# A change to a kernel

A Trainium2 kernel in raw Bass. Each change is traced through the code before it is run; then its result is given, and at the end why.

## The inputs

From the reference program:

~~~python
D_MODEL = 1024
BATCH = 1
SEQ = 512
DEPTH = 1
DEC_BATCH = 8
DEC_SEQ = 1
PAST_LEN = 2048
PAGE_SIZE = 128
HEAD_DIM = 64
N_HEADS = 8
N_KV_HEADS = 2
GROUP = N_HEADS // N_KV_HEADS
ATTN_WIDTH = N_HEADS * HEAD_DIM
KV_WIDTH = N_KV_HEADS * HEAD_DIM
POOL_WIDTH = D_MODEL - ATTN_WIDTH
POOL_WINDOWS = (2, 4, 8, 16)
POOL_GROUP = POOL_WIDTH // len(POOL_WINDOWS)
POOL_BUF = max(POOL_WINDOWS) - 1
IN_WIDTH = ATTN_WIDTH + 2 * KV_WIDTH + POOL_WIDTH
WINDOW = 128
ATTN_BLOCK = 128
N_BUCKETS = 32
MAX_EXACT = 16
REL_MAX_DIST = 128
N_EXPERTS = 32
TOP_K = 4
D_FF = D_MODEL
SWIGLU_LIMIT = 7.0
SWIGLU_ALPHA = 1.702
MOE_BLOCK = 128
EPS = 1e-6
NEG_INF = -1e30
kernel_name = "hybrid_swa_pool_moe_adaln_step"
_drawn_inputs = setup_inputs
def setup_inputs(seed: int = 0) -> dict:
    key = jax.random.key(seed)
    ks = jax.random.split(key, 26)
    def nrm(k, shape, scale):
        return jax.random.normal(k, shape, jnp.float32) * scale
    W_BUF = min(WINDOW, PAST_LEN)
    D = D_MODEL
    return {
        'x_prompt': nrm(ks[0], (BATCH, SEQ, D), 1.0),
        'x_sample': nrm(ks[1], (DEC_BATCH, DEC_SEQ, D), 1.0),
        'cache_k': nrm(ks[2], (DEPTH, DEC_BATCH, W_BUF, N_KV_HEADS, HEAD_DIM), 1.0),
        'cache_v': nrm(ks[3], (DEPTH, DEC_BATCH, W_BUF, N_KV_HEADS, HEAD_DIM), 1.0),
        'state_pool': nrm(ks[4], (DEPTH, DEC_BATCH, POOL_BUF, POOL_WIDTH), 1.0),
        'c_prompt': nrm(ks[5], (BATCH, D), 1.0),
        'c_sample': nrm(ks[6], (DEC_BATCH, D), 1.0),
        'rel_bias': nrm(ks[7], (N_BUCKETS, N_HEADS), 0.5),
        'norm_mix': 1.0 + nrm(ks[8], (DEPTH, D), 0.1),
        'w_ada': nrm(ks[9], (DEPTH, D, 6 * D), D ** -0.5),
        'b_ada': nrm(ks[10], (DEPTH, 6 * D), 0.02),
        'w_in': nrm(ks[11], (DEPTH, D, IN_WIDTH), D ** -0.5),
        'q_norm': 1.0 + nrm(ks[12], (DEPTH, HEAD_DIM), 0.1),
        'k_norm': 1.0 + nrm(ks[13], (DEPTH, HEAD_DIM), 0.1),
        'sinks': nrm(ks[14], (DEPTH, N_HEADS), 1.0),
        'w_pool': nrm(ks[15], (DEPTH, len(POOL_WINDOWS), POOL_GROUP, POOL_GROUP), POOL_GROUP ** -0.5),
        'pool_scale': 0.5 + nrm(ks[16], (DEPTH, POOL_WIDTH), 0.1),
        'w_out': nrm(ks[17], (DEPTH, D, D), D ** -0.5),
        'norm_ffn': 1.0 + nrm(ks[18], (DEPTH, D), 0.1),
        'w_router': nrm(ks[19], (DEPTH, D, N_EXPERTS), D ** -0.5),
        'b_router': nrm(ks[20], (DEPTH, N_EXPERTS), 0.01),
        'w1': nrm(ks[21], (DEPTH, N_EXPERTS, D, 2 * D_FF), D ** -0.5),
        'b1': nrm(ks[22], (DEPTH, N_EXPERTS, 2 * D_FF), 0.01),
        'w2': nrm(ks[23], (DEPTH, N_EXPERTS, D_FF, D), D_FF ** -0.5),
        'b2': nrm(ks[24], (DEPTH, N_EXPERTS, D), 0.01),
    }
def setup_inputs(seed=0):
    import zlib
    import numpy as np
    out = dict(_drawn_inputs(seed))
    spreads = {}
    factors = {'b1': 8.0, 'b2': 8.0}
    for name, (base, spread) in spreads.items():
        noise = np.random.default_rng([zlib.crc32(name.encode()), seed]).standard_normal(out[name].shape)
        drawn = base * np.exp(spread * noise) if base else spread * noise
        out[name] = __import__('jax').numpy.asarray(drawn.astype(out[name].dtype))
    for name, factor in factors.items():
        out[name] = (out[name] * factor).astype(out[name].dtype)
    return out
~~~

## The kernel

This version passes the check below. Parts that the changes do not touch are left out, as marked.

~~~python
from contextlib import ExitStack
import numpy as np
import concourse.bass as bass
from concourse import mybir
from concourse.alu_op_type import AluOpType as ALU
ACT = mybir.ActivationFunctionType
AX_X = mybir.AxisListType.X
F32, F32R, BF16, I32, U32 = (mybir.dt.float32, mybir.dt.float32r, mybir.dt.bfloat16, mybir.dt.int32,
                             mybir.dt.uint32)
P = 128
D = 1024
SEQ, NS = 512, 8
# ... lines 13 to 18 left out
NE, TOPK, DFF = 32, 4, 1024
LIMIT, ALPHA, EPS, NEG = 7.0, 1.702, 1e-6, -1e30
TP = SEQ // P
# ... lines 22 to 30 left out
ORDER = "CCBBCBDDADDBBCCDADCBDDADCBCBCBDD"
PINNED = 2
SPLIT = "AB"
CAP = {"A": 256, "B": 128, "C": 64, "D": 32}
ROWS_PER = {"A": 1, "B": 1, "C": 2, "D": 4}
HALVES = {"A": 4, "B": 2, "C": 1, "D": 1}
# ... lines 37 to 50 left out
BB = counted([2 if c == "A" else 1 for c in ORDER])
GATHERED = [16 * sum(2 if c == "A" else 1 for c in ORDER[p % 2:p + 1:2]) for p in range(NE)]
def pe_order():
    units = []
    for p in range(NE + 1):
        up = [(p, u) for u in range(W1_UNITS)] if p < NE else []
        down = [(p - 1, u) for u in range(W1_UNITS, UNITS)] if p else []
        cut = 4 if p < NE and ORDER[p] == "A" else W1_UNITS
# ... lines 59 to 65 left out
for after, unit in zip(FREED, LOADS[RING:]):
# ... lines 67 to 71 left out
def unit_dmas(p, u):
    return 2 if u < W1_UNITS and ORDER[p] == "A" else 1
# ... lines 74 to 303 left out
def head(nc, m):
# ... lines 305 to 454 left out
    def load_unit(sp, e, p, u):
# ... lines 456 to 463 left out
        elif ORDER[p] == "A":
# ... lines 465 to 474 left out
    with nc.Block() as block:
# ... lines 476 to 712 left out
        def _(act):
# ... lines 714 to 718 left out
            def norm_x(t):
# ... lines 720 to 729 left out
                nc.scalar.activation(m.rstd[0:R, t:t + 1], m.ssq[0:R, t:t + 1], ACT.Sqrt, scale=1.0 / D,
                                     bias=m.eps[0:R, :]).then_inc(s.rms_ready, 1)
                act.wait_ge(s.rstd_ready, t + 1)
                nc.scalar.activation(m.xn[0:R, t % 2, :], m.xs[0:R, t, :], ACT.Copy,
                                     scale=m.rstd[0:R, t:t + 1]).then_inc(s.xn_ready, 1)
# ... lines 735 to 762 left out
            for t in range(TT):
# ... lines 764 to 768 left out
                if t:
                    act.wait_ge(s.hss_ready, t)
                nc.scalar.activation(m.sq[0:R, 0:512], zq[0:R, :], ACT.Square).then_inc(s.sq_ready, 1)
                nc.scalar.activation(m.sq[0:R, 512:640], zk[0:R, 0:KVW], ACT.Square).then_inc(s.sq_ready, 1)
                nc.scalar.copy(m.vt[0:R, t, :], zk[0:R, KVW:2 * KVW]).then_inc(s.vt_ready, 1)
                act.wait_ge(s.hss_ready, t + 1)
                if t:
                    act.wait_ge(s.qk_ready, t)
                nc.scalar.activation(m.hrs[0:R, :], m.hss[0:R, :], ACT.Sqrt, scale=1.0 / HD,
                                     bias=m.eps[0:R, :]).then_inc(s.hrms_ready, 1)
                if t:
                    take_qT(t - 1)
            take_qT(TP)
            for g in range(4):
                act.wait_ge(s.u_ready, g + 1)
                if not g:
                    act.wait_ge(s.pad_ready, 3)
                nc.scalar.copy(m.U[:, g, BUF:], bank[4 + g][:]).then_inc(s.U_ready, 1)
            def exps(t, heads):
                if not heads[0]:
                    act.wait_ge(s.sm_ready, t + 1)
                    if t:
                        act.wait_ge(s.o_ready, t)
                c0 = 0 if t else P
                for h in heads:
                    row = m.Pb[t % 2][:, h, c0:]
                    e = nc.scalar.activation(row, row, ACT.Exp, bias=m.negm[:, h:h + 1], accum_out=m.den[:, h:h + 1])
                    if h % 2:
                        e.then_inc(s.p_ready, 1)
                if heads[-1] == NH - 1:
                    nc.scalar.activation(m.esink[:], m.esink[:], ACT.Exp).then_inc(s.e_ready, 1)
            def take_PT(t, pairs):
                for j in pairs:
                    act.wait_ge(s.pt_tr, 4 * t + j + 1)
                    if 4 * t + j >= 2:
                        act.wait_ge(s.pv_done, 4 * t + j - 1)
                    if t:
                        nc.scalar.copy(m.PT[:, j % 2, :], bank[j % 2][:]).then_inc(s.pt_ev, 1)
                    else:
                        nc.scalar.copy(m.PT[:, j % 2, :].rearrange("p (a b n) -> p a b n", a=2, b=2)[:, :, 1, :],
                                       bank[j % 2][:].rearrange("p (a b n) -> p a b n", a=2, b=2)[:, :, 1, :]
                                       ).then_inc(s.pt_ev, 1)
            def take_attn(t):
                act.wait_ge(s.at_tr, t + 1)
                nc.scalar.copy(m.mixT[:, 0:4, tok(t)],
# ... lines 814 to 822 stand in the diff
                if t < TP - 1:
                    exps(t + 1, range(4 if t else 0, NH))
                act.wait_ge(s.pm_ready, t + 1)
                nc.scalar.activation(m.mixT[:, 4 + t, 0:SEQ], bank[4][:], ACT.Copy,
                                     scale=m.vecsT[:, 8 + t:9 + t]).then_inc(s.pm_done, 1)
            take_attn(TP - 1)
            act.wait_ge(s.pms_ready, 1)
            for g in range(4):
                nc.scalar.activation(m.mixT[:, 4 + g, SEQ:TOK], bank[2][:, g * NS:(g + 1) * NS], ACT.Copy,
                                     scale=m.vecsT[:, 8 + g:9 + g]).then_inc(s.pms_done, 1)
            def squares(t):
                R, n = ROWS[t], TURN.index(t)
                act.wait_ge(s.x1_ready, n + 1)
                if n:
                    act.wait_ge(s.ss2_ready, n)
                nc.scalar.activation(m.junk[0:R, :], m.xs[0:R, t, :], ACT.Square,
                                     accum_out=m.ss2[0:R, t:t + 1]).then_inc(s.ss2_ready, 1)
                act.wait_ge(s.ss2_ready, n + 1)
                nc.scalar.activation(m.rs2[0:R, t:t + 1], m.ss2[0:R, t:t + 1], ACT.Sqrt, scale=1.0 / D,
                                     bias=m.eps[0:R, :]).then_inc(s.rms2_ready, 1)
            def take_h2T(t):
                n = TURN.index(t)
                for half in range(2):
                    act.wait_ge(s.h2_tr, 2 * n + half + 1)
                    if n and not half:
                        act.wait_ge(s.rt_ready, n)
                    nc.scalar.copy(m.h2T[:, 4 * half:4 * half + 4, 0:ROWS[t]],
                                   bank[half][:].rearrange("p (k n) -> p k n", k=4)[:, :, 0:ROWS[t]]
                                   ).then_inc(s.h2T_ready, 1)
            def store_rows(t):
                n = TURN.index(t)
                act.wait_ge(s.h2_ready, n + 1)
                act.dma_start(m.h2d[tok(t), :], m.h2[0:ROWS[t], n % 2, :]).then_inc(h2_free[n % 2], 16)
                act.dma_start(y_rows(o, t), m.xs[0:ROWS[t], t, :]).then_inc(m.x1_last, 16)
            def gate_exps(t):
                R = ROWS[t]
                act.wait_ge(s.gate_in, TURN.index(t) + 1)
                nc.scalar.activation(m.ge[0:R, t, :], m.logits[0:R, t, :], ACT.Exp, bias=m.gmax[0:R, t:t + 1])
                nc.scalar.activation(m.v8[0:R, t, 0:TOPK], m.v8[0:R, t, 0:TOPK], ACT.Exp, bias=m.gmax[0:R, t:t + 1],
                                     accum_out=m.gsum[0:R, t:t + 1]).then_inc(s.gate_exp, 1)
            warmed = [0]
            def table(function):
                if warmed[0]:
                    act.wait_ge(s.warm, warmed[0])
                warmed[0] += 1
# ... lines 868 to 1173 left out
        def _(pe):
# ... lines 1175 to 1249 left out
                    mm(bank[6][0:64, 0:P + 1], m.rel64[:].rearrange("p b h -> p (b h)"), m.oh_s[:], start=True,
                       stop=True).then_inc(s.bias64_tr, 1)
                    pe.wait_ge(s.bias64_ready, 1)
                if t == TP:
                    pe.wait_ge(s.h_ready, KC + 1)
                if t == TP:
                    pe.wait_ge(s.mr_ready, 4)
                    for k in range(KC):
                        for g in range(4):
                            last = mm(bank[3][32 * g:32 * g + R, 0:320], m.hT[:, k, tok(t)],
                                      m.w_in[:, k, 320 * g:320 * g + 320], start=(k == 0), stop=(k == KC - 1))
                    last.then_inc(s.z_ready, 1)
                    turn_qk(t - 1)
                    continue
                if t >= 2:
                    pe.wait_ge(s.qk_ready, t - 1)
                    pe.wait_ge(s.vt_ready, t - 1)
                for k in range(KC):
                    if not t:
                        if not k % 2:
                            bias_line(k)
                            bias_line(k + 1)
                        pe.wait_ge(win_in[k // 2], 16)
                        pe.wait_ge(s.h_ready, k + 1)
                    mm(bank[b][0:R, :], m.hT[:, k, tok(t)], m.w_in[:, k, 0:512], start=(k == 0), stop=(k == KC - 1))
                    last = mm(bank[b + 1][0:R, 0:256], m.hT[:, k, tok(t)], m.w_in[:, k, 512:768], start=(k == 0),
                              stop=(k == KC - 1))
                last.then_inc(s.z_ready, 1)
                if t:
                    turn_qk(t - 1)
            for g in range(4):
                if not g % 2:
                    pe.wait_ge(s.vt_ready, 3 + g // 2)
                    pe.wait_ge(s.qk_ready, 3 + g // 2)
                for k in range(KC):
                    last = mm(bank[4 + g][:], m.w_in[:, k, 768 + g * P:768 + (g + 1) * P], m.hT[:, k, 0:SEQ],
                              start=(k == 0), stop=(k == KC - 1))
                last.then_inc(s.u_ready, 1)
            turn_qk(TP)
            pe.wait_ge(s.us_rows, 2)
            for g in range(4):
                last = tr(bank[3][:, g * NS:(g + 1) * NS], m.uslast[:, g * P:(g + 1) * P], m.ident[0:NS, 0:NS])
            last.then_inc(s.us_tr, 1)
            pe.wait_ge(s.qT_ready, TT)
            pe.wait_ge(s.small_in, 12 * 16)
# ... lines 1295 to 1305 stand in the diff
                        pe.wait_ge(s.U_ready, j + 1)
                    if not j and t >= 2:
                        pe.wait_ge(s.pm_done, t - 1)
                    if j == 3 and t >= 2:
                        pe.wait_ge(s.mr_ready, 2 * t + 2)
                    g, odd = j // 2, j % 2
                    half = slice(64 * odd, 64 * odd + 64)
                    for a in range(2):
                        last = mm(bank[4 + j][:, a * 256 + c0:a * 256 + 256], m.qT[half, 2 * g + a, tok(t)],
                                  m.kT[half, g, t * P - P + c0:t * P + P], start=True, stop=True)
                    last.then_inc(s.sc_ready, 1)
            def turn_P(t, j):
                pe.wait_ge(s.p_ready, 4 * t + j + 1)
                if 4 * t + j >= 2:
                    pe.wait_ge(s.pt_ev, 4 * t + j - 1)
                else:
                    pe.wait_ge(s.spT_ready, 1)
                    pe.wait_ge(s.kT_ready, TT)
                for a in range(2):
                    for kb in range(0 if t else 1, 2):
                        last = tr(bank[j % 2][:, (2 * a + kb) * P:(2 * a + kb + 1) * P],
                                  m.Pb[t % 2][:, 2 * j + a, kb * P:(kb + 1) * P], m.ident[:])
                last.then_inc(s.pt_tr, 1)
            def values(t, j):
                pe.wait_ge(s.pt_ev, 4 * t + j + 1)
                if not j:
                    if t:
                        pe.wait_ge(s.at_ev, t)
                    else:
                        pe.wait_ge(s.Us_ready, 1)
                for a in range(2):
                    h = 2 * j + a
                    g = h // GROUP
                    for kb in range(0 if t else 1, 2):
                        last = mm(bank[3][:, h * HD:(h + 1) * HD], m.PT[:, j % 2, (2 * a + kb) * P:(2 * a + kb + 1) * P],
                                  m.vt[:, t - 1 + kb, g * HD:(g + 1) * HD], start=(kb == (0 if t else 1)),
                                  stop=(kb == 1))
                last.then_inc(s.pv_done, 1)
            def turn_attn(t):
                pe.wait_ge(s.attn_ready, t + 1)
                for c in range(4):
                    last = tr(bank[3][:, c * P:(c + 1) * P], m.attn[:, c * P:(c + 1) * P], m.ident[:])
                last.then_inc(s.at_tr, 1)
# ... lines 1349 to 1362 stand in the diff
                turn_P(t, 2)
                values(t, 1)
                turn_P(t, 3)
                ada(4 * t + 10)
                pe.wait_ge(s.pooled, t + 1)
                pe.wait_ge(s.sc_used, 4 * min(t + 2, TP))
                if t:
                    pe.wait_ge(s.pm_done, t)
                mm(bank[4][:], m.w_pool[:, t, :], m.dT[:], start=True, stop=True).then_inc(s.pm_ready, 1)
                values(t, 2)
                ada(4 * t + 11)
                values(t, 3)
            turn_attn(TP - 1)
            pe.wait_ge(s.newkv_in, 32)
            pe.wait_ge(s.sc_used, 4 * TP)
            pe.wait_ge(s.pt_ev, 4 * TP)
            for half in range(2):
                for b in range(4):
                    last = tr(bank[(6, 1)[half]][:, b * P:(b + 1) * P], m.Kc[:, 4 * half + b, :], m.ident[:])
                last.then_inc(s.kc_tr, 1)
            for g in range(4):
                last = tr(bank[0][0:BUF, g * P:(g + 1) * P], m.U[:, g, SEQ:SEQ + BUF], m.ident[:])
            last.then_inc(s.ur_tr, 1)
            pe.wait_ge(s.wout_in, 64)
            pe.wait_ge(s.pm_done, 4)
            pe.wait_ge(s.at_ev, TP)
            def sample_scores():
                pe.wait_ge(s.dTs_ready, 4)
                pe.wait_ge(s.mr_ready, CHUNKS)
                for g in range(4):
                    last = mm(bank[2][:, g * NS:(g + 1) * NS], m.w_pool[:, g, :], m.dTs[:, g, :], start=True, stop=True)
                last.then_inc(s.pms_ready, 1)
                pe.wait_ge(s.kcT_ready, 2)
                pe.wait_ge(s.qs_ready, NH)
                pe.wait_ge(s.ur_ready, 1)
                for b in range(NS):
                    for g in range(NKV):
                        c = (b * NKV + g) * GROUP
                        last = mm(bank[1 - g][:, c:c + GROUP], m.KcT[64 * g:64 * g + 64, b, :], m.qsT[64 * g:64 * g + 64, g, b, :],
                                  start=True, stop=True)
                last.then_inc(s.s_sc, 1)
            def sample_values():
                pe.wait_ge(s.s_pts, 1)
                for b in range(NS):
                    for g in range(NKV):
# ... lines 1408 to 1498 left out
def experts(nc, m):
# ... lines 1500 to 1511 left out
    bias_used, out_ev, scat_done = sem("b12_used"), sem("out_ev"), sem("scat_done")
# ... lines 1513 to 1516 left out
    sample_step, sample_ready, scat_sample, scaled = (sem(n) for n in ("sample_step", "sample_ready", "scat_sample",
# ... lines 1518 to 1528 left out
    def blocks(c):
        return 2 if c == "A" else 1
# ... lines 1531 to 1538 left out
    def gate_up(c, h):
        if c == "A":
# ... lines 1541 to 1547 left out
    def out_banks(c, b):
        if c == "A" and b:
# ... lines 1550 to 1562 left out
    def act_place(c, h):
        if c == "A":
# ... lines 1565 to 1569 left out
    with nc.Block() as block:
        @block.sync
        def _(sp):
# ... lines 1573 to 1600 left out
            sp.wait_ge(unit_used, extra * UNITS + ALL_USED)
            sp.wait_ge(scat_sample, extra * 16 + 16 * BB[NE])
            sp.dma_start(m.yfs[:], by_64(m.sums)).then_inc(sums_in, 16)
            sp.wait_ge(f_ready, 1)
            sp.wait_ge(scat_done, extra * 16 + 16 * BB[NE])
            sp.dma_start(by_64(y_rows(o, TP)), m.yfs[:]).then_inc(f_out, 16)
            sp.wait_ge(f_out, 16)
        @block.gpsimd
        def _(gp):
            limit = {n: gp.to_reg(TOK * n - 1) for n in (1, 2, 4)}
            y_limit = {n: gp.to_reg(SEQ * n - 1) for n in (1, 2, 4)}
            sums_limit = {n: gp.to_reg(NS * n - 1) for n in (1, 2, 4)}
            def load_bias(e, buf):
                gp.dma_start(m.bt[buf], m.bd[ds(e), :, :].rearrange("e r c -> (e r) c")).then_inc(bias_in[buf], 16)
            def bias(p):
                if p < NE:
                    if p >= BIAS_BUFS:
                        gp.wait_ge(bias_used, p - BIAS_BUFS + 1)
                    load_bias(experts_of[p], p % BIAS_BUFS)
            def copy_columns(e, buf):
                gp.tensor_copy(m.pcol[:, buf, :], m.posm[:, ds(e), :].rearrange("p e t -> p (e t)")).then_inc(pc_ready, 1)
                gp.tensor_copy(m.pb[:, buf].rearrange("p t w -> p (t w)"),
                               m.found[:, ds(e), :, :].rearrange("p e t w -> p (e t w)")).then_inc(pc_ready, 1)
            def pick(p, e):
                if p >= 4:
                    gp.wait_ge(i_done, p - 2)
                copy_columns(e, p % 4)
            def pick_static(p):
                if p < NE:
                    experts_of[p] = gp.value_load(m.eid[0:1, p:p + 1], min_val=0, max_val=NE - 1)
                    pick(p, experts_of[p])
            def gather(p):
                if p >= NE:
                    return
                n = ROWS_PER[ORDER[p]]
                gp.wait_ge(idx_ready, p + 1)
                if p >= 2:
                    gp.wait_ge(tx_tr, HB[p - 1])
                for b in range(blocks(ORDER[p])):
                    gp.indirect_dma_start(m.xg[p % 2][:, b, 0:D // n], None, h2d_of[n],
                                          bass.IndirectOffsetOnAxis(ap=m.slot_tok[:, p % 6, b:b + 1], axis=0),
                                          bounds_check=limit[n], oob_is_err=False).then_inc(xg_in[p % 2], 16)
            def scatter_samples(p):
                n = ROWS_PER[ORDER[p]]
                gp.wait_ge(sample_ready, p + 1)
# ... lines 1646 to 1653 stand in the diff
                                          compute_op=ALU.add).then_inc(scat_sample, 16)
            def scatter(p):
                n = ROWS_PER[ORDER[p]]
# ... lines 1657 to 1664 stand in the diff
                    gp.indirect_dma_start(y_of[n],
                                          bass.IndirectOffsetOnAxis(ap=m.slot_tok[:, p % 6, b:b + 1], axis=0),
                                          scaled_rows(p, b), None, bounds_check=y_limit[n], oob_is_err=False,
                                          compute_op=ALU.add).then_inc(scat_done, 16)
            experts_of = [0] * NE
            bias(0)
            gp.wait_ge(xg_init, 1)
            gather(0)
            gp.wait_ge(gates_ready, 1)
            experts_of[1] = 1
            pick(1, 1)
            gp.wait_ge(xg_init, 2)
            gather(1)
            bias(1)
            gp.wait_ge(eid_ready, 1)
            for p in range(2, 4):
                pick_static(p)
            gp.wait_ge(xg_init, 3)
# ... lines 1683 to 1692 stand in the diff
                e = gp.value_load(m.eid[0:1, ds(x + NE)], min_val=0, max_val=NE - 1)
                gp.wait_ge(bias_used, x + NE)
                gp.sem_inc(gathers, 1)
                load_bias(e, 0)
                gp.wait_ge(i_done, x + (NE + 1))
                gp.tensor_copy(m.bcol[:], m.base[:, ds(x)]).then_inc(pc_ready, 1)
                copy_columns(e, 0)
                gp.wait_ge(idx_ready, x + (NE + 1))
                gp.wait_ge(tx_tr, x * 2 + HB[NE])
                gp.sem_inc(gathers, 1)
                gp.indirect_dma_start(m.xg[0][:, 0, :], None, m.h2d,
                                      bass.IndirectOffsetOnAxis(ap=m.slot_tok[:, 0, 0:1], axis=0),
                                      bounds_check=limit[1], oob_is_err=False).then_inc(xg_in[0], 16)
                gp.wait_ge(out_ev, x + (BB[NE] + 1))
                gp.wait_ge(scat_sample, x * 16 + 16 * BB[NE])
                gp.sem_inc(stores, 1)
                gp.indirect_dma_start(m.sums, bass.IndirectOffsetOnAxis(ap=m.slot_sample[:, 0, 0:1], axis=0),
                                      m.ost[:], None, bounds_check=sums_limit[1], oob_is_err=False,
                                      compute_op=ALU.add).then_inc(scat_sample, 16)
                gp.wait_ge(scaled, x + (BB[NE] + 1))
                gp.wait_ge(scat_done, x * 16 + 16 * BB[NE])
                gp.sem_inc(stores, 1)
                gp.indirect_dma_start(y, bass.IndirectOffsetOnAxis(ap=m.slot_tok[:, 0, 0:1], axis=0),
                                      m.ost[:], None, bounds_check=y_limit[1], oob_is_err=False,
                                      compute_op=ALU.add).then_inc(scat_done, 16)
                gp.wait_ge(scat_done, x * 16 + 16 * (BB[NE] + 1))
            gp.wait_ge(extra_ready, 1)
            extras(gp, one)
        @block.scalar
        def _(act):
            def take_x(c, g, buf, before, split):
                k, n = x_place(c, g)
                to = (m.xTh if split else m.xT)[buf]
                act.wait_ge(tx_tr, before + g + 1)
                nc.scalar.copy(to[:, k:k + n, :].rearrange("p k n -> p (k n)"), bank[6][:, 0:n * P]).then_inc(x_ev, 1)
            def take_act(c, h, before, split):
                k, n = act_place(c, h)
                to = m.aTh if split else m.aT
                act.wait_ge(ta_tr, before + h + 1)
                nc.scalar.activation(to[:, k:k + n, :].rearrange("p k n -> p (k n)"), bank[7][:, 0:n * P],
                                     ACT.Copy, scale=1.0 / ALPHA).then_inc(a_ev, 1)
            def swish(c, h, before):
                gate = gate_up(c, h)[2]
                act.wait_ge(gmin_ready, before + h + 1)
                nc.scalar.activation(gate, gate, ACT.Silu, scale=ALPHA).then_inc(silu_ready, 1)
            def gated(p):
# ... lines 1739 to 1742 left out
                for b in range(blocks(c)):
                    k = BB[p] + b
                    if k and not b and p < NE - 1:
                        act.wait_ge(scat_done, 16 * k)
                    outs = out_banks(c, b)
                    for n, src in enumerate(outs):
                        w = src.shape[-1]
                        done = nc.scalar.activation(out_rows(p, b)[:, n * w:(n + 1) * w], src, ACT.Copy,
                                                    scale=m.slot_gate[:, p % 6, b:b + 1])
                    done.then_inc(out_ev, 1)
# ... lines 1753 to 1769 left out
            def last_act(p, n):
                if p >= 0:
                    c = ORDER[p]
                    h = (2 if c == "A" else 0) + n
# ... lines 1774 to 1778 left out
            for p in range(NE):
                c = ORDER[p]
                if c == "A":
# ... lines 1782 to 1815 left out
            def one(x):
# ... lines 1817 to 1823 left out
                act.wait_ge(scat_done, x * 16 + 16 * BB[NE])
                for n, src in enumerate(out_banks("B", 0)):
                    done = nc.scalar.activation(m.ost[:, n * 512:(n + 1) * 512], src, ACT.Copy,
                                                scale=m.slot_gate[:, 0, 0:1])
                done.then_inc(out_ev, 1)
# ... lines 1829 to 1831 left out
        def _(v):
# ... lines 1833 to 1838 left out
                return m.rows[:, at:at + n]
            def one_hot(p):
                if p >= NE:
                    return
                c = ORDER[p]
                parts = ROWS_PER[c]
                n = CAP[c]
                if p:
                    v.wait_ge(pc_ready, 2 * p)
                    v.wait_ge(i_done, p + 1)
                at, slot = m.pcol[:, p % 4, :] if p else m.posm[:, 0, :], row(C_SLOT, n)
                if parts == 1:
                    v.tensor_tensor(m.oh[:, :, 0:n], at.unsqueeze(2).to_broadcast([P, TT, n]),
                                    slot.unsqueeze(1).to_broadcast([P, TT, n]), ALU.is_equal).then_inc(oh_ready, 1)
                else:
                    shape = [P, TT, parts, n]
                    v.tensor_tensor(m.oh[:, :, 0:P].rearrange("p t (q n) -> p t q n", q=parts),
                                    at.unsqueeze(2).unsqueeze(3).to_broadcast(shape),
                                    slot.unsqueeze(1).unsqueeze(2).to_broadcast(shape),
                                    ALU.is_equal).then_inc(oh_ready, 1)
            def indices(p):
                if p >= NE:
                    return
                c = ORDER[p]
                n, b = ROWS_PER[c], blocks(c)
                v.wait_ge(i_done, p + 2 if p else 1)
                if p >= 6:
                    v.wait_ge(scat_done, 16 * BB[p - 5])
                slots(n, b, p % 6, p + 1)
            def slots(n, b, buf, count):
                found = bank[6][:, 0:5 * b].rearrange("p (b w) -> p b w", w=5)
                v.tensor_reduce(m.slot_raw[:, 0:b], found[:, :, 0:2], AX_X, ALU.add).then_inc(idx_step, 1)
                if count > 1:
                    v.tensor_reduce(m.slot_gate[:, buf, 0:b], found[:, :, 2:5], AX_X, ALU.add)
                v.wait_ge(idx_step, count)
                v.tensor_scalar(m.slot_tok[:, buf, 0:b], m.slot_raw[:, 0:b], float(n),
                                m.offs[:, n // 2:n // 2 + 1], ALU.mult, ALU.add).then_inc(idx_ready, 1)
                v.tensor_scalar(m.sample_row[:, 0:b], m.slot_raw[:, 0:b], float(n),
                                m.offs[:, 3 + n // 2:4 + n // 2], ALU.mult, ALU.add).then_inc(sample_step, 1)
                v.wait_ge(sample_step, count)
                v.scalar_tensor_tensor(m.slot_sample[:, buf, 0:b], m.sample_row[:, 0:b], -64.0, m.sample_row[:, 0:b],
                                       ALU.mult, ALU.max).then_inc(sample_ready, 1)
            def scale(p):
                if p < 0:
                    return
                n, w = ROWS_PER[ORDER[p]], D // ROWS_PER[ORDER[p]]
                if not p:
                    v.wait_ge(gf_in, 16)
                for b in range(blocks(ORDER[p])):
                    if p < NE - 1:
                        v.wait_ge(scat_sample, 16 * (BB[p] + b + 1))
                    else:
                        v.wait_ge(out_ev, BB[p] + b + 1)
                    for q in range(n):
                        part = slice(P // n * q, P // n * q + P // n)
                        last = v.tensor_tensor(scaled_rows(p, b)[part], out_rows(p, b)[part],
                                               m.gf[part, w * q:w * q + w], ALU.mult)
                    last.then_inc(scaled, 1)
            def limit(c, h, before, first):
                g, u, gate, up = gate_up(c, h)
                v.wait_ge(act_ready, before + first)
                v.tensor_scalar(gate, g, LIMIT, None, ALU.min).then_inc(gmin_ready, 1)
                v.wait_ge(ta_tr, before + first)
                v.tensor_scalar(up, u, LIMIT, -LIMIT, ALU.min, ALU.max).then_inc(gu_free, 1)
            def glu(c, h, before):
                _, _, gate, up = gate_up(c, h)
                v.wait_ge(gu_free, before + h + 1)
                v.wait_ge(silu_ready, before + h + 1)
                v.scalar_tensor_tensor(up, up, 1.0, gate, ALU.add, ALU.mult).then_inc(act_ready, 1)
            def swiglu(p, first, place):
                c = ORDER[p]
                v.wait_ge(unit_used, place)
                if p >= 2 and ORDER[p - 2] == "A" and c in "AB":
                    v.wait_ge(scat_done, 16 * BB[p - 1])
                if c in SPLIT:
                    limit(c, first, HB[p], first)
                    low_to(place + 2)
                    limit(c, first + 1, HB[p], first)
                    glu(c, first, HB[p])
                    glu(c, first + 1, HB[p])
                else:
                    limit(c, 0, HB[p], 0)
                    low_to(place + 2)
                    glu(c, 0, HB[p])
            low_count = [0]
            def low_to(place):
                while low_count[0] < len(SPLIT_UNITS) and USED[SPLIT_UNITS[low_count[0]]] <= place:
                    n = low_count[0]
                    slot = SLOT[SPLIT_UNITS[n]]
                    for h in range(2):
                        half = slice(h * D, (h + 1) * D)
                        v.wait_ge(hi_done, 2 * n + h + 1)
                        v.tensor_tensor(m.rawr[slot][:, half], m.raw[:, slot, half],
                                        m.hi[:, (2 * n + h) % HI, :].bitcast(F32), ALU.subtract).then_inc(lo_done, 1)
                    low_count[0] += 1
            def low_x(p, g):
                if p < NE and ORDER[p] in SPLIT and g < HALVES[ORDER[p]]:
                    k, n = x_place(ORDER[p], g)
                    v.wait_ge(x_ev, HB[p] + g + 1)
                    v.tensor_tensor(m.xTl[p % 2][:, k:k + n, :].rearrange("p k n -> p (k n)"), bank[6][:, 0:n * P],
                                    m.xTh[p % 2][:, k:k + n, :].bitcast(F32).rearrange("p k n -> p (k n)"),
# ... lines 1940 to 1947 left out
            def last_act(p, n):
                low_act(p, (2 if ORDER[p] == "A" else 0) + n)
# ... lines 1950 to 1989 left out
                step(v.tensor_tensor(ge, ge, m.mask[:, 3:5, :], ALU.mult))
                step(v.tensor_tensor(ge, ge, m.gsum[:, 3:5].unsqueeze(2).to_broadcast(both), ALU.mult))
                step(v.tensor_copy(g1, ge))
                step(v.tensor_tensor(ge, ge, g1, ALU.subtract))
                step(v.tensor_copy(g2, ge))
                step(v.tensor_tensor(ge, ge, g2, ALU.subtract))
                v.tensor_copy(g3, ge).then_inc(gates_ready, 1)
            one_hot(0)
            v.memset(m.xg[0][:, 0, 0:512], 0.0).then_inc(xg_init, 1)
            indices(0)
            gates()
            v.memset(m.xg[1][:, 0, 0:512], 0.0).then_inc(xg_init, 1)
            v.wait_ge(i_done, 2)
            v.tensor_reduce(m.slot_gate[:, 0, 0:1], bank[6][:, 8:11].unsqueeze(1), AX_X, ALU.add).then_inc(gates_ready, 1)
            one_hot(1)
            indices(1)
            ranks()
            v.memset(m.xg[1][:, 0, 512:D], 0.0)
            v.memset(m.xg[0][:, 0, 512:D], 0.0)
            v.memset(m.xg[0][:, 1, :], 0.0).then_inc(xg_init, 1)
            one_hot(2)
            for p in range(NE):
                c = ORDER[p]
                if c == "A":
                    low_to(USED[p, 0] + 2)
                    last_act(p - 1, 0)
                    low_to(USED[p, 1] + 2)
                    last_act(p - 1, 1)
                    low_to(USED[p, 2] + 1)
                    indices(p + 2)
                    low_to(USED[p, 3])
                    one_hot(p + 3)
                    low_to(USED[p, 3] + 1)
                    scale(p - 2)
                    swiglu(p, 0, USED[p, 3])
                    low_to(USED[p, 4] + 2)
                    low_act(p, 0)
                    low_to(USED[p, 5] + 2)
                    low_act(p, 1)
                    low_to(USED[p, 7] + 1)
                    swiglu(p, 2, USED[p, 7])
                    continue
                low_to(USED[p, 1] + 2)
                last_act(p - 1, 0)
                low_to(USED[p, 2] + 1)
# ... lines 2035 to 2044 stand in the diff
                swiglu(p, 0, USED[p, 7])
                if p == ORDER.index("A") - 2:
                    extra_passes()
            low_to(ALL_USED)
            last_act(NE - 1, 0)
            last_act(NE - 1, 1)
            scale(NE - 2)
            scale(NE - 1)
            def one(x):
                v.wait_ge(pc_ready, x * 3 + (2 * NE + 1))
                v.scalar_tensor_tensor(m.oh[:, :, 0:P], m.pcol[:, 0, :].unsqueeze(2).to_broadcast([P, TT, P]), m.bcol[:, 0:1],
                                       row(C_SLOT, P).unsqueeze(1).to_broadcast([P, TT, P]), ALU.subtract,
                                       ALU.is_equal).then_inc(oh_ready, 1)
                v.wait_ge(i_done, x + (NE + 2))
                v.wait_ge(scat_done, x * 16 + 16 * BB[NE])
                slots(1, 1, 0, x + (NE + 1))
                v.wait_ge(unit_used, x * UNITS + (ALL_USED + W1_UNITS))
                for h in range(2):
                    limit("B", h, x * 2 + HB[NE], 0)
                for h in range(2):
                    glu("B", h, x * 2 + HB[NE])
                v.wait_ge(scat_sample, x * 16 + 16 * (BB[NE] + 1))
                v.tensor_tensor(m.ost[:], m.ost[:], m.gf[:], ALU.mult).then_inc(scaled, 1)
            v.wait_ge(extra_ready, 1)
            extras(v, one)
            v.wait_ge(last_in, 2 * 16)
            v.wait_ge(sums_in, 16)
            v.tensor_tensor(m.yfs[:], m.yfs[:], m.gfs[:], ALU.mult).then_inc(f_scaled, 1)
            v.wait_ge(f_scaled, 1)
            v.tensor_tensor(m.yfs[:], m.yfs[:], m.xfs[:], ALU.add).then_inc(f_ready, 1)
        @block.tensor
        def _(pe):
            tr = nc.tensor.transpose
            def mm(out, lhsT, rhs, start=False, stop=False):
                return nc.tensor.matmul(out, lhsT, rhs, start=start, stop=stop, skip_group_check=True)
            def find(c, table, w=5):
                for b in range(blocks(c)):
                    for t in range(TT):
                        last = mm(bank[6][:, 5 * b:5 * b + w], m.oh[:, t, b * P:(b + 1) * P], table[:, t, 0:w],
                                  start=not t, stop=t == TP)
                last.then_inc(i_done, 1)
            def find_slots(p):
                if p < NE:
                    pe.wait_ge(oh_ready, p + 1)
                    if p > 1:
# ... lines 2090 to 2119 left out
            def up_bias(c, j, bias):
                if c == "A":
# ... lines 2122 to 2182 left out
            def three(banks, high, low, hi, lo, stop):
                for n in range(2):
                    mm(banks[n], high, hi[:, 512 * n:512 * n + 512])
                for n in range(2):
                    mm(banks[n], high, lo[:, 512 * n:512 * n + 512])
                for n in range(2):
                    last = mm(banks[n], low, hi[:, 512 * n:512 * n + 512], stop=stop)
                return last
            def split_unit(p, u):
                c, n, slot = ORDER[p], NTH[p, u], SLOT[p, u]
                for h in range(2):
# ... lines 2194 to 2200 left out
                    elif c == "A":
# ... lines 2202 to 2219 left out
            def down(p):
# ... lines 2221 to 2223 left out
                if p:
                    pe.wait_ge(out_ev, BB[p])
# ... lines 2226 to 2233 left out
            def turn_last_act(p, n):
                if p >= 0:
                    c = ORDER[p]
                    h = (2 if c == "A" else 0) + n
# ... lines 2238 to 2252 left out
            for p in range(NE):
# ... lines 2254 to 2257 left out
                if p >= 2 and ORDER[p - 2] == "A" and c in "AB":
                    pe.wait_ge(out_ev, BB[p - 1])
# ... lines 2260 to 2263 left out
                if c == "A":
# ... lines 2265 to 2297 left out
            def one(x):
# ... lines 2299 to 2309 left out
                pe.wait_ge(out_ev, x + BB[NE])
# ... lines 2311 to 2381 left out
~~~

## The check

Each version is built for the chip and then run in the instruction-level simulator with its race detector on. The run must end, and the outputs must be finite and agree with the reference within bounds. A version can fail by a data race, a semaphore race, a deadlock, NaN or inf, wrong values, a read of memory that it has not written, or a refusal by the build. The simulator fills memory that was never written with NaN and refuses most reads of bytes that still belong to an earlier tile.

## Change 1, to the kernel above

~~~diff
--- before.py
+++ after.py
@@ -814,9 +814,10 @@
                                bank[3][:].rearrange("p (k n) -> p k n", k=4)).then_inc(s.at_ev, 1)
             exps(0, range(NH))
             for t in range(TP):
+                take_PT(t, (0, 1))
                 if t:
                     take_attn(t - 1)
-                take_PT(t, (0, 1, 2))
+                take_PT(t, (2,))
                 if 0 < t < TP - 1:
                     exps(t + 1, range(0, 4))
                 take_PT(t, (3,))
@@ -1295,11 +1296,11 @@
             for g in range(4):
                 last = tr(bank[0][:, g * 120:(g + 1) * 120], m.sp[:, g * P:(g + 1) * P], m.ident[0:120, 0:120])
             last.then_inc(s.sp_tr, 1)
-            def score(t):
+            def score(t, banks=range(4)):
                 c0 = 0 if t else P
                 pe.wait_ge(s.qT_ready, t + 1)
                 pe.wait_ge(s.kT_ready, t + 1)
-                for j in range(4):
+                for j in banks:
                     if t:
                         pe.wait_ge(s.sc_used, 4 * (t - 1) + j + 1)
                     else:
@@ -1349,14 +1350,16 @@
             score(0)
             for t in range(TP):
                 if t + 1 < TP:
-                    score(t + 1)
+                    score(t + 1, range(3 if t else 4))
                 ada(4 * t + 8)
                 if not t:
                     ada(4 * t + 9)
                 turn_P(t, 0)
+                if 0 < t < TP - 1:
+                    score(t + 1, (3,))
+                turn_P(t, 1)
                 if t:
                     turn_attn(t - 1)
-                turn_P(t, 1)
                 if t:
                     ada(4 * t + 9)
                 values(t, 0)
@@ -1646,8 +1649,8 @@
                 for b in range(blocks(ORDER[p])):
                     k = BB[p] + b
                     gp.wait_ge(out_ev, k + 1)
-                    if k:
-                        gp.wait_ge(scat_sample, 16 * k)
+                    if p:
+                        gp.wait_ge(scat_sample, 16 * BB[p])
                     gp.indirect_dma_start(sums_of[n],
                                           bass.IndirectOffsetOnAxis(ap=m.slot_sample[:, p % 6, b:b + 1], axis=0),
                                           out_rows(p, b), None, bounds_check=sums_limit[n], oob_is_err=False,
@@ -1657,8 +1660,8 @@
                 for b in range(blocks(ORDER[p])):
                     k = BB[p] + b
                     gp.wait_ge(scaled, k + 1)
-                    if k:
-                        gp.wait_ge(scat_done, 16 * k)
+                    if p:
+                        gp.wait_ge(scat_done, 16 * BB[p])
                     else:
                         gp.wait_ge(m.x1_out, 3 * 16)
                         gp.wait_ge(m.x1_last, 2 * 16)
@@ -1683,10 +1686,13 @@
             for p in range(NE + 2):
                 if p:
                     bias(p + 1)
-                if p >= 2:
+                rows_first = 2 <= p < NE and ORDER[p] == "A"
+                if rows_first:
                     scatter_samples(p - 2)
                 pick_static(p + 4)
                 gather(p + 2)
+                if p >= 2 and not rows_first:
+                    scatter_samples(p - 2)
                 if p >= 2:
                     scatter(p - 2)
             def one(x):
@@ -2035,10 +2041,11 @@
                 indices(p + 2)
                 low_to(USED[p, 3] + 1)
                 last_act(p - 1, 1)
-                scale(p - 2)
                 low_to(USED[p, 4] + 1)
                 for g in range(4):
                     low_to(USED[p, 4 + g] + 1)
+                    if g == 1:
+                        scale(p - 2)
                     low_x(p + 1, g)
                     if not g:
                         one_hot(p + 3)
~~~

### Trace

1. The hunks in order.
 - ACT: `take_PT(t, (0, 1))` goes ahead of `take_attn(t - 1)`. It touches banks 0, 1, 3, `m.PT`, `m.mixT`, `pt_tr`, `pt_ev`, `pv_done`, `at_tr`, `at_ev`.
 - PE: `score(t, banks=range(4))` can now be issued in parts, on banks 4 to 7.
 - PE loop: bank 7's score for t = 1, 2 moves behind `ada(4t+8)` and `turn_P(t, 0)`; `turn_P(t, 1)` moves ahead of `turn_attn(t - 1)`.
 - Pool `scatter_samples`: the wait on `scat_sample` becomes `16 * BB[p]` for every block, no longer `16 * k`.
 - Pool `scatter`: the same change on `scat_done`.
 - Pool loop: `scatter_samples(p - 2)` goes behind `pick_static` and `gather` unless pass p is an A.
 - DVE: in non-A passes `scale(p - 2)` moves to g == 1.

2. Does PE/ACT lock up at t = 1? PE: `score(2, range(3))` waits for `sc_used` 5, 6, 7. `turn_P(1, 0)` waits for `p_ready` 5 and `pt_ev` 3. Then `score(2, (3,))` waits for `sc_used` 8 and `mr_ready` 6. `turn_P(1, 1)` waits for `p_ready` 6 and `pt_ev` 4. ACT's `exps(1, ...)` and all four `take_PT(0, ...)` precede these in ACT's order. ACT then takes j = 0 with `pt_tr` 5 and `pv_done` 3, and j = 1 with `pt_tr` 6 and `pv_done` 4; PE issued `values(0, 3)` earlier. Both transposes now come before `turn_attn(0)`, so ACT reaches `take_attn(0)`. `values(1, 0)` waits for `at_ev` 1 and `pt_ev` 5. No cycle.

3. t = 3: `t + 1 < TP` is false and `0 < t < TP - 1` is false, so no score is issued. At t = 0 all four banks are scored. Each score(1..3) is issued once per bank, and `sc_ready` still rises in order j = 0..3. Order holds.

4. Can `values(t, 0)` overwrite bank 3 before ACT reads the transposed attention? `pe.wait_ge(s.at_ev, t)` stands in front of it, and at j = 0 it covers `take_attn(t - 1)`. `m.PT[:, 1]` is rewritten for (1, 1) only after `pv_done` 4, the last reader (0, 3). Closed.

5. Does `ada(4t+8)` share bank 7 with the delayed score? The body of `ada` and its bank choice are left out. Score at j = 3 for t + 1 waits for `mr_ready` 2t + 4, which at t = 1 is 6. The units 4t+8 and onward would belong to later chunks. The printed lines do not place those chunks, so nothing is found here.

6. Pool order in a non-A pass, p = 11: `gather(13)` waits for `idx_ready` 14 and `tx_tr` HB[12]. DVE runs `indices(13)` before `scale(9)`, and `indices(13)` waits for `scat_done` 16 * BB[8], whose scatter was issued in an earlier Pool iteration. HB[12] covers transposes through pass 11, which feed pass 11 itself. `pick_static(15)` waits for `i_done` 13. None depends on `scale(9)`, so Pool reaches `scatter_samples(9)` and DVE passes. `low_x(12, 0)` and `one_hot(14)` stand as before, ahead of or beside `scale`.

7. Pass 8, an A: DVE has `indices(10)`, `one_hot(11)`, then `scale(6)`; `rows_first` keeps Pool's old order. At the tail, p = 32 and 33, `gather` and `pick_static` do nothing, and the scatters of 30 and 31 follow. `scale(NE - 1)` waits for `out_ev`. No new cycle shows. Slot buffers: (p + 2) % 6 differs from (p - 2) % 6.

8. Block waits at non-A passes: blocks = 1, so k = BB[p], and `if p` equals `if k`; pass 0 takes the `else`. Identical.

9. A passes sit at p = 8, 16, 22. BB[8] = 8 and BB[9] = 10. Old: b = 0 waits for `scat_sample` 128, b = 1 waits for 144, so one DMA is in flight. New: both wait for 128. Block 1 waits additionally for `out_ev` 10 only, and ACT can already have reached it. So two indirect DMAs can be in flight, each adding 16 to the same `scat_sample`.

10. Who waits for a value between 128 and 160? DVE in `scale(8)`: `v.wait_ge(scat_sample, 16 * (BB[p] + b + 1))`. At b = 0 this is 144, at b = 1 it is 160. Before, 144 could be met only by block 0's sixteen increments. Now part of block 0's and part of block 1's can sum to 16. The Trainium skill, page "DMA: Bandwidth & Descriptors", says that two DMAs in flight on one semaphore let a wait pass before the earlier has landed, and that DMAs on one queue are not ordered in completion. Could another wait close it? `scale` has none for block 0 besides this one; the line is unchanged by the diff.

11. What does that wait guard? `scatter_samples` reads `out_rows(8, 0)`, and `scale` then writes `scaled_rows(8, 0)`. Their definitions are left out; in `one(x)` the counterpart is in place on `m.ost`. If they alias here, the early pass also overwrites a source still being read. The ambiguous wait exists either way.

12. `scat_done`: its printed waits are at pass boundaries, among them `16 * BB[p-5]`, `16 * BB[p-1]`, and `16 * k` with `not b`. With both blocks of p = 8 in flight from 128 to 160, no printed wait asks for 144. Both increments fall under a total, so that semaphore is sound.

13. Do the two accumulating DMAs of one A pass meet in DRAM? One expert's slots hold distinct tokens, so valid rows differ in `y` and `sums`; the two blocks cannot add to one row. A detector working on whole tensors might still object, since the old wait of 144 is gone. That is possible, not shown by the printed lines.

14. Weighing: the attention half and the Pool/DVE reorder trace clean. The surviving fault is DVE's wait for `scat_sample` 144 at pass 8, repeated at 16 and 22, while two DMAs increment that semaphore. It depends on no operand layout and comes before any data effect of it. The remaining doubt is whether the check treats same-queue DMAs as finishing in order. The forecast is a semaphore race.

Verdict before the run: it fails with a semaphore race (chance of passing: 30 in 100).

### Result

The version failed with a semaphore race.

~~~text
SemaphoreRace: DVE (I-8449) waits for semaphore $153 scat_sample >= 144, which can be met by Pool (I-5753) (incremented it to 144) and also by Pool (I-5756) (incremented it to 160): on hardware the wait may pass after either.
~~~

## Trying a fix

Step 10 found this: DVE's wait in `scale` for `scat_sample` >= 144, with Pool I-5753 (to 144) and I-5756 (to 160) both in flight. The wait has to ask for the pass total, `16 * BB[p + 1]`; restoring Pool's per-block wait would undo the overlap.

~~~diff
--- before.py
+++ after.py
@@ -1893,5 +1893,5 @@
                 for b in range(blocks(ORDER[p])):
                     if p < NE - 1:
-                        v.wait_ge(scat_sample, 16 * (BB[p] + b + 1))
+                        v.wait_ge(scat_sample, 16 * BB[p + 1])
                     else:
                         v.wait_ge(out_ev, BB[p] + b + 1)
~~~

At 160 the wait counts both DMAs of pass 8, and the next increment is ordered behind Pool's own wait for 160. Single-block passes keep their value. Pool issues both sample scatters before `scatter(8)`, without needing `scaled`, so no cycle arises. The printed `scat_done` waits already stand at pass totals. What remains is that a data race between the two overlapping accumulates on `sums` or `y`, or a wait in left-out lines, was hidden. Chance of passing: 77 in 100.

The patched version passed the check.

The run confirms that a DVE wait at the pass total satisfies the check with both scatters of an A pass overlapping; it was not run on a chip. The patch cures the fault and keeps every hunk of the change. It gives up only the multiply of block 0 while block 1's `scat_sample` DMA is still in flight. No run tested the change's hunks one by one.

## Why change 1 failed

The deciding rule is the one step 10 takes from the Trainium skill's DMA page: while two DMAs that increment one semaphore are in flight, only the full total tells that both have landed. Before the change, Pool's `16 * k` held block 1 back until block 0's increments were in, so the intermediate count had one meaning.

On a chip the wait really can pass early. Whether data suffers depends on `scaled_rows` overwriting `out_rows` while block 0's DMA still reads it. Those definitions are left out; `one(x)` does scale `m.ost` in place, so harm is plausible but not run.

The trace in hindsight. Steps 9 and 10 decided it, and both hold. Step 12 correctly cleared `scat_done`, whose printed waits ask only for pass totals. The patched version keeps both scatter hunks, so the check did not object to step 13's two accumulating DMAs, and the attention and Pool reorders of steps 2 to 7 pass it as well. The last sentence of step 6 is wrong in one point: before the change `scale(p - 2)` stood ahead of `low_x(p + 1, 0)` and `one_hot(p + 3)`, and the change puts it behind them, so their order is not as before. Step 5 rested on the left-out body of `ada`, and step 11 on left-out definitions; whether the rows alias stays open.

To carry over. When a change lets two DMAs that increment one semaphore be in flight together, check every wait on that semaphore, on all engines, for a value between the count before the first and the total after both.
